# Rebalancing the long convolution and the yb remainder across TensorE, VectorE and GpSimd, with the second layer-norm statistic moved inside an output group

A Trainium2 kernel in raw Bass, reviewed for correctness before it was run.

## The reference

~~~python
import math
import jax, jax.numpy as jnp
from jax import lax
import numpy as np
D_MODEL = 2048
BATCH = 1
SEQ = 256
DEPTH = 2
PLE_DIM = 256
D_A = D_MODEL // 2
A_GROUPS = 8
CONV_A_WIDTH = 31
D_B = D_MODEL // 2
RG_HEADS = 8
RG_HEAD_DIM = D_B // RG_HEADS
CONV_B_WIDTH = 4
RG_C = 8.0
SB_HEADS = 16
SB_HEAD_DIM = D_MODEL // SB_HEADS
BLOCK_Q = 128
D_FF = 4 * D_MODEL
N_EVEN = (DEPTH + 1) // 2
N_ODD = DEPTH // 2
EPS = 1e-6
D_IN_REC = 2 * D_A + 2 * D_B
kernel_name = "hybrid_conformer_rglru_stickbreaking_trunk"
def rms_norm(x, g):
    xf = x.astype(jnp.float32)
    y = xf * lax.rsqrt(jnp.mean(xf * xf, axis=-1, keepdims=True) + EPS)
    return (y * g.astype(jnp.float32)).astype(x.dtype)
def layer_norm(x, g, b):
    xf = x.astype(jnp.float32)
    mu = jnp.mean(xf, axis=-1, keepdims=True)
    var = jnp.mean(jnp.square(xf - mu), axis=-1, keepdims=True)
    y = (xf - mu) * lax.rsqrt(var + EPS)
    return (y * g.astype(jnp.float32) + b.astype(jnp.float32)).astype(x.dtype)
def causal_depthwise_conv(x, w, b):
    k_width = w.shape[0]
    out = lax.conv_general_dilated(
        x, w[:, None, :].astype(x.dtype), window_strides=(1,), padding=[(k_width - 1, 0)],
        dimension_numbers=("NWC", "WIO", "NWC"), feature_group_count=x.shape[-1])
    return out + b
def rg_lru(x, w_a, b_a, w_x, b_x, lam):
    bsz, seq, ch = x.shape
    xh = x.reshape(bsz, seq, RG_HEADS, RG_HEAD_DIM)
    r = jax.nn.sigmoid(jnp.einsum("bshi,hij->bshj", xh, w_a).reshape(bsz, seq, ch) + b_a)
    i = jax.nn.sigmoid(jnp.einsum("bshi,hij->bshj", xh, w_x).reshape(bsz, seq, ch) + b_x)
    log_a = -RG_C * r.astype(jnp.float32) * jax.nn.softplus(-lam.astype(jnp.float32))
    a = jnp.exp(log_a)
    mult = jnp.sqrt(-jnp.expm1(2.0 * log_a))
    u = mult * (i * x).astype(jnp.float32)
    def combine(c1, c2):
        a1, u1 = c1
        a2, u2 = c2
        return a1 * a2, a2 * u1 + u2
    _, h = lax.associative_scan(combine, (a, u), axis=1)
    return h.astype(x.dtype)
def conv_recurrent_mixer(hn, w_in, conv_a_w, conv_a_b, ln_a_g, ln_a_b,
                         conv_b_w, conv_b_b, w_rg_a, b_rg_a, w_rg_x, b_rg_x, rg_lambda, w_out):
    u = hn @ w_in
    a_val, a_gate, xr, gr = jnp.split(u, [D_A, 2 * D_A, 2 * D_A + D_B], axis=-1)
    ya = a_val * jax.nn.sigmoid(a_gate)
    ya = causal_depthwise_conv(ya, conv_a_w, conv_a_b)
    ya = jax.nn.silu(layer_norm(ya, ln_a_g, ln_a_b))
    xr = causal_depthwise_conv(xr, conv_b_w, conv_b_b)
    yb = rg_lru(xr, w_rg_a, b_rg_a, w_rg_x, b_rg_x, rg_lambda) * jax.nn.gelu(gr)
    return jnp.concatenate([ya, yb], axis=-1) @ w_out
def stick_breaking_attention(q, k, v):
    bsz, nh, seq, dh = q.shape
    n_blocks = seq // BLOCK_Q
    scale = 1.0 / math.sqrt(dh)
    q_blocks = q.reshape(bsz, nh, n_blocks, BLOCK_Q, dh).transpose(2, 0, 1, 3, 4)
    key_pos = jnp.arange(seq)
    def one_block(args):
        q_blk, blk_idx = args
        z = jnp.einsum("bhqd,bhkd->bhqk", q_blk, k,
                       preferred_element_type=jnp.float32) * scale
        q_pos = blk_idx * BLOCK_Q + jnp.arange(BLOCK_Q)
        mask = key_pos[None, :] < q_pos[:, None]
        log_one_minus = jnp.where(mask, -jax.nn.softplus(z), 0.0)
        key_axis = log_one_minus.ndim - 1
        tail = lax.cumsum(log_one_minus, axis=key_axis, reverse=True) - log_one_minus
        log_w = jax.nn.log_sigmoid(z) + tail
        w = jnp.where(mask, jnp.exp(log_w), 0.0)
        return jnp.einsum("bhqk,bhkd->bhqd", w.astype(v.dtype), v)
    out = lax.map(one_block, (q_blocks, jnp.arange(n_blocks)))
    return out.transpose(1, 2, 0, 3, 4).reshape(bsz, nh, seq, dh)
def stick_breaking_mixer(hn, w_qkv, w_o):
    bsz, seq, _ = hn.shape
    qkv = hn @ w_qkv
    q, k, v = jnp.split(qkv, 3, axis=-1)
    to_heads = lambda t: t.reshape(bsz, seq, SB_HEADS, SB_HEAD_DIM).transpose(0, 2, 1, 3)
    o = stick_breaking_attention(to_heads(q), to_heads(k), to_heads(v))
    o = o.transpose(0, 2, 1, 3).reshape(bsz, seq, D_MODEL)
    return o @ w_o
def squared_relu_mlp(hn, w_up, w_down):
    return jnp.square(jax.nn.relu(hn @ w_up)) @ w_down
def setup_inputs(seed: int = 0) -> dict:
    key = jax.random.key(seed)
    ks = jax.random.split(key, 32)
    f32 = jnp.float32
    nrm = lambda k, shape, fan_in: jax.random.normal(k, shape, f32) * (fan_in ** -0.5)
    gain = lambda k, shape: 1.0 + 0.05 * jax.random.normal(k, shape, f32)
    small = lambda k, shape: 0.02 * jax.random.normal(k, shape, f32)
    a_c = jax.random.uniform(ks[16], (N_EVEN, D_B), f32, 0.9, 0.999)
    a0 = a_c ** (1.0 / RG_C)
    rg_lambda = jnp.log(a0) - jnp.log1p(-a0)
    return {
        "x": jax.random.normal(ks[0], (BATCH, SEQ, D_MODEL), f32),
        "p": jax.random.normal(ks[1], (DEPTH, BATCH, SEQ, PLE_DIM), f32),
        "norm_mix_g": gain(ks[2], (DEPTH, D_MODEL)),
        "norm_mlp_g": gain(ks[3], (DEPTH, D_MODEL)),
        "norm_ple_g": gain(ks[4], (DEPTH, D_MODEL)),
        "norm_f_g": gain(ks[5], (D_MODEL,)),
        "w_in_rec": nrm(ks[6], (N_EVEN, D_MODEL, D_IN_REC), D_MODEL),
        "conv_a_w": nrm(ks[7], (N_EVEN, CONV_A_WIDTH, D_A), CONV_A_WIDTH),
        "conv_a_b": small(ks[8], (N_EVEN, D_A)),
        "ln_a_g": gain(ks[9], (N_EVEN, D_A)),
        "ln_a_b": small(ks[10], (N_EVEN, D_A)),
        "conv_b_w": nrm(ks[11], (N_EVEN, CONV_B_WIDTH, D_B), CONV_B_WIDTH),
        "conv_b_b": small(ks[12], (N_EVEN, D_B)),
        "w_rg_a": nrm(ks[13], (N_EVEN, RG_HEADS, RG_HEAD_DIM, RG_HEAD_DIM), RG_HEAD_DIM),
        "b_rg_a": small(ks[14], (N_EVEN, D_B)),
        "w_rg_x": nrm(ks[15], (N_EVEN, RG_HEADS, RG_HEAD_DIM, RG_HEAD_DIM), RG_HEAD_DIM),
        "b_rg_x": small(ks[17], (N_EVEN, D_B)),
        "rg_lambda": rg_lambda,
        "w_out_rec": nrm(ks[18], (N_EVEN, D_A + D_B, D_MODEL), D_A + D_B),
        "w_qkv": nrm(ks[19], (N_ODD, D_MODEL, 3 * D_MODEL), D_MODEL),
        "w_o_attn": nrm(ks[20], (N_ODD, D_MODEL, D_MODEL), D_MODEL),
        "w_mlp_up": nrm(ks[21], (DEPTH, D_MODEL, D_FF), D_MODEL),
        "w_mlp_down": nrm(ks[22], (DEPTH, D_FF, D_MODEL), D_FF),
        "w_ple_proj": nrm(ks[23], (DEPTH, PLE_DIM, D_MODEL), PLE_DIM),
        "w_ple_gate": nrm(ks[24], (DEPTH, D_MODEL, D_MODEL), D_MODEL),
    }
def reference(x, p, norm_mix_g, norm_mlp_g, norm_ple_g, norm_f_g, w_in_rec, conv_a_w, conv_a_b,
              ln_a_g, ln_a_b, conv_b_w, conv_b_b, w_rg_a, b_rg_a, w_rg_x, b_rg_x, rg_lambda,
              w_out_rec, w_qkv, w_o_attn, w_mlp_up, w_mlp_down, w_ple_proj, w_ple_gate):
    h = x
    for i in range(DEPTH):
        j = i // 2
        hn = rms_norm(h, norm_mix_g[i])
        if i % 2 == 0:
            mix = conv_recurrent_mixer(hn, w_in_rec[j], conv_a_w[j], conv_a_b[j], ln_a_g[j], ln_a_b[j],
                                       conv_b_w[j], conv_b_b[j], w_rg_a[j], b_rg_a[j], w_rg_x[j],
                                       b_rg_x[j], rg_lambda[j], w_out_rec[j])
        else:
            mix = stick_breaking_mixer(hn, w_qkv[j], w_o_attn[j])
        h = h + mix
        h = h + squared_relu_mlp(rms_norm(h, norm_mlp_g[i]), w_mlp_up[i], w_mlp_down[i])
        gate = jax.nn.sigmoid(rms_norm(h, norm_ple_g[i]) @ w_ple_gate[i])
        h = h + (p[i] @ w_ple_proj[i]) * gate
    return rms_norm(h, norm_f_g)
_drawn_inputs = setup_inputs
def setup_inputs(seed=0):
    import zlib
    import numpy as np
    out = dict(_drawn_inputs(seed))
    spreads = {}
    factors = {'norm_ple_g': 7.326, 'conv_a_b': 3.157, 'ln_a_b': 6.832, 'b_rg_a': 52.824, 'b_rg_x': 29.04}
    for name, (base, spread) in spreads.items():
        noise = np.random.default_rng([zlib.crc32(name.encode()), seed]).standard_normal(out[name].shape)
        drawn = base * np.exp(spread * noise) if base else spread * noise
        out[name] = __import__('jax').numpy.asarray(drawn.astype(out[name].dtype))
    for name, factor in factors.items():
        out[name] = (out[name] * factor).astype(out[name].dtype)
    return out
~~~

## The kernel before

This version passed the check below.

Parts that the change does not touch are left out, as marked.

~~~python
from contextlib import ExitStack
import concourse.bass as bass
from concourse import mybir
P = 128
D = 2048
T = 256
DA = D // 2
DB = D // 2
CA = 31
CB = 4
DH = 128
NT = D // P
NG = D // T
NRAW = 4
NSPL = 8
EPS = 1e-6
PAD_A = CA - 1
PAD_B = CB - 1
XRP = PAD_B + T + 1
ALU = mybir.AluOpType
ACT = mybir.ActivationFunctionType
F32 = mybir.dt.float32
F32R = mybir.dt.float32r
AX_X = mybir.AxisListType.X
G_REC, C_REC = 0, 2
C_RG = 16
G_GLU, C_GLU = 8, 34
G_OUTB, C_OUTB = 16, 66
G_PLE0, C_PLE0 = 24, 82
G_OUTA, C_OUTA = 32, 87
G_MLP0, C_MLP0 = 40, 103
G_GATE0, C_GATE0 = 104, 359
G_QKV, C_QKV = 112, 391
G_PLE1, C_PLE1 = 136, 487
G_OUT1, C_OUT1 = 144, 492
G_MLP1, C_MLP1 = 152, 524
G_GATE1, C_GATE1 = 216, 780
CHUNKS = 812
H_MLP0, H_GATE0, H_OUT1, H_MLP1, H_GATE1 = 0, 32, 40, 48, 80
NDG = 22
TAPS_PE = (14, 14, 14, 12)
TAPS_POOL = 12
FIRSTS = CA - TAPS_POOL
def taps_upto(pair):
    return sum(TAPS_PE[:pair])
def steps_upto(pair):
    return sum(FIRSTS + CA - n for n in TAPS_PE[:pair])
NPROD = 5
def prod_slot(pair, k):
    return (pair * TAPS_POOL + k) % NPROD
def pool_adds(pair, k):
    return pair * (TAPS_POOL - 1) + max(k, 1)
LAM_STEPS = 17
OUT_PIECES = ((0, 2), (2, 6), (6, 11), (11, 16))
SUMMED = tuple(k for k in range(C_GLU + 17, C_PLE0, 2) if (k - C_GLU - 17) % 8 < 6)
def cuts(m):
    return m - sum(1 for k in SUMMED if k < m)
def sums(m):
    return sum(1 for k in SUMMED if k < m and k % NSPL == m % NSPL)
GAIN = 0
CONV_A_W = GAIN + 7 * NT
CONV_A_B = CONV_A_W + 8 * CA
LN_G = CONV_A_B + 8
LN_B = LN_G + 8
CONV_B_W = LN_B + 8
CONV_B_B = CONV_B_W + 8 * CB
RG_BA = CONV_B_B + 8
RG_BX = RG_BA + 8
LAMBDA = RG_BX + 8
NPAR = LAMBDA + 8
def trunk(nc, xT, pT, par, w_in, w_rg_a, w_rg_x, w_out, w_qkv, w_o, w_up, w_down, w_proj, w_gate, outT):
    with ExitStack() as ctx:
        def sb(name, shape, dt=F32):
            return ctx.enter_context(nc.sbuf_tensor(name, shape, dt))
        def sem(name):
            return ctx.enter_context(nc.semaphore(name))
        raw = sb("raw", [P, NRAW, 4, 256])
        spl = sb("spl", [P, NSPL, 4, 2, 256], F32R)
        h = sb("h", [P, NT, T])
        cross = sb("cross", [P, 2, T])
        tv = sb("tv", [P, 2, T])
        nacc = sb("nacc", [P, T])
# ... lines 83 to 94 left out
        XA = sb("XA", [P, NT, 2, T], F32R)
        with nc.sbuf_tensor("glu", [P, 8, PAD_A + T], F32) as glu, \
                nc.sbuf_tensor("xrp", [P, 2, XRP], F32) as xrp, \
                nc.sbuf_tensor("rest", [P, 8 * 2 * T - 8 * (PAD_A + T) - 2 * XRP], F32) as rest, \
                nc.sbuf_tensor("rg", [P, 8, 2, T], F32) as rg:
            prod = rest[:, 0:NPROD * T].rearrange("p (k n) -> p k n", k=NPROD)
        XB = sb("XB", [P, NT, 2, T], F32R)
        with nc.sbuf_tensor("qk0", [P, 2, 2, 2, T], F32R) as qk0, nc.sbuf_tensor("v0", [P, 2, 2, T], F32R) as v0, \
                nc.sbuf_tensor("te", [P, 2, 384], F32) as te:
            pass
        pp = sb("pp", [P, NT, T])
        with nc.sbuf_tensor("wrg", [P, 2, 4, 2, 256], F32R) as wrg:
            pass
        with nc.sbuf_tensor("mlt", [P, 8, T], F32) as mlt, nc.sbuf_tensor("dec", [P, 8, T], F32) as dec:
            pass
        with nc.sbuf_tensor("y", [P, 8, T], F32) as y, nc.sbuf_tensor("y2", [P, T], F32) as y2, \
                nc.sbuf_tensor("dg", [P, NDG, P], F32) as dg, nc.sbuf_tensor("ident", [P, P], F32) as ident:
# ... lines 112 to 117 left out
        ps = ctx.enter_context(nc.psum_tensor("ps", [P, 4, 512], F32))
        Z = ctx.enter_context(nc.psum_tensor("Z", [P, 2, 512], F32))
        O = ctx.enter_context(nc.psum_tensor("O", [P, 2, 512], F32))
# ... lines 121 to 174 left out
        rg_done = sem("rg_done")
        rg_act = sem("rg_act")
        rg_vec = sem("rg_vec")
        ln_part = sem("ln_part")
# ... lines 179 to 204 left out
        ple_done = sem("ple_done")
        yb_tiles = sem("yb_tiles")
        ya_tiles = sem("ya_tiles")
        lam_abs = sem("lam_abs")
# ... lines 209 to 227 left out
        def _(sp):
# ... lines 229 to 303 left out
            for i in range(4):
                load_group(C_GLU + 8 * i, 0, w_in[0], i * 256)
                load_group(C_GLU + 8 * i + 4, 0, w_in[0], i * 256 + DA)
            half_square(C_OUTB, w_out[0], DA)
            load_ple(C_PLE0, 0)
            half_square(C_OUTA, w_out[0], 0)
# ... lines 310 to 321 left out
            load_ple(C_PLE1, 1)
            square(C_OUT1, w_o[0])
            mlp(1, C_MLP1)
            square(C_GATE1, w_gate[1])
            for q, (t0, t1) in enumerate(OUT_PIECES):
                sp.wait_ge(out_ready, q + 1)
                sp.dma_start(outT[t0 * P:t1 * P, :].rearrange("(t p) n -> p t n", p=P),
                             h[:, t0:t1, :]).then_inc(stored, 16)
            sp.wait_ge(stored, 64)
        @block.gpsimd
        def _(pool):
            pool.memset(onesD[:, :], 1.0 / D)
            pool.memset(onesA[:, :], 1.0 / DA)
            pool.memset(epsb[:, :], EPS)
            pool.memset(y2[:, 0:P], 1.0)
            pool.memset(glu[:, :, 0:PAD_A], 0.0)
            pool.memset(xrp[:, :, 0:PAD_B], 0.0)
            pool.memset(tl[:, 0, 0:P], -1.0)
            pool.memset(tl[:, 1, 0:P], 1.0).then_inc(consts_ready, 1)
            pool.wait_ge(consts_ready, 1)
            pool.affine_select(out=tl[:, 0, P:2 * P], in_=tl[:, 0, 0:P], compare_op=ALU.is_ge, fill=0.0, base=0,
                               pattern=[[-1, P]], channel_multiplier=1)
            pool.affine_select(out=ident[:, :], in_=y2[:, 0:P], compare_op=ALU.is_equal, fill=0.0, base=0,
                               pattern=[[-1, P]], channel_multiplier=1)
            pool.affine_select(out=mask[:, :], in_=tl[:, 1, 0:P], compare_op=ALU.is_gt, fill=0.0, base=0,
                               pattern=[[1, P]], channel_multiplier=-1).then_inc(consts_ready, 1)
            for n, m in enumerate(SUMMED):
                pool.wait_ge(hi_ready, m + 1)
                w = spl[:, m % NSPL, :, :, :]
                pool.tensor_tensor(w[:, :, 1, :], raw[:, m % NRAW, :, :], w[:, :, 0, :].bitcast(F32),
                                   ALU.subtract).then_inc(lo_summed[m % NSPL], 16)
                pair, turn = n // 3, n % 3
                for k in range(max(1, turn * TAPS_POOL // 3), (turn + 1) * TAPS_POOL // 3):
                    pool.wait_ge(prod_ready, pair * TAPS_POOL + k + 1)
                    o = y[:, 2 * pair, :]
                    if k == 1:
                        pool.tensor_tensor(o, prod[:, prod_slot(pair, 0), :], prod[:, prod_slot(pair, 1), :],
                                           ALU.add).then_inc(pool_step, 1)
                    else:
                        pool.wait_ge(pool_step, pool_adds(pair, k - 1))
                        pool.tensor_tensor(o, o, prod[:, prod_slot(pair, k), :], ALU.add).then_inc(pool_step, 1)
            pool.wait_ge(att_tiles, 8)
            pool.memset(tl[:, 0, 0:P], 1.0).then_inc(ident_ready, 1)
            pool.wait_ge(ident_ready, 1)
            pool.affine_select(out=tl[:, 1, 0:P], in_=tl[:, 0, 0:P], compare_op=ALU.is_equal, fill=0.0, base=0,
                               pattern=[[-1, P]], channel_multiplier=1).then_inc(ident_ready, 1)
        @block.tensor
        def _(pe):
            def hi_product(b, m, q, o, x, kt, start, tokens_out):
                c, w = slice(o * P, (o + 1) * P), spl[:, m % NSPL, :, :, :]
                if tokens_out:
                    pe.matmul(ps[:, b + o, :], x[:, kt, 0, c], w[:, q, :, :], start=start, stop=False)
                else:
                    pe.matmul(ps[:, b + o, :], w[:, q, 0, c], x[:, kt, :, :], start=start, stop=False)
            def lo_product(b, m, q, o, x, kt, stop, tokens_out):
                c, w = slice(o * P, (o + 1) * P), spl[:, m % NSPL, :, :, :]
                if tokens_out:
                    return pe.matmul(ps[:, b + o, 0:256], x[:, kt, 1, c], w[:, q, 0, :], start=False, stop=stop)
                return pe.matmul(ps[:, b + o, 0:256], w[:, q, 1, c], x[:, kt, 0, :], start=False, stop=stop)
            def chunk(b, m, it, x, kt0, first, last, tokens_out=False, releases=1):
                lo_there(pe, m, it)
                for q in range(4):
                    for o in range(2):
                        hi_product(b, m, q, o, x, kt0 + q, first and q == 0, tokens_out)
                    for o in range(2):
                        mm = lo_product(b, m, q, o, x, kt0 + q, last and q == 3, tokens_out)
                mm.then_inc(chunk_used, releases)
            def whole(g, gi, m, it, x, tiles=None):
                b = 2 * (g % 2)
                if counts(g - 1, gi):
                    pe.wait_ge(sum_ready, gi + (g - 1))
                for j in range(4):
                    if tiles is not None:
                        pe.wait_ge(*tiles[j])
                    pe.wait_ge(hi_ready, it * 8 + (m + j + 1))
                    for q in range(4):
                        for o in range(2):
                            hi_product(b, m + j, q, o, x, 4 * j + q, j == 0 and q == 0, False)
                for j in range(4):
                    lo_there(pe, m + j, it)
                    for q in range(4):
                        for o in range(2):
                            mm = lo_product(b, m + j, q, o, x, 4 * j + q, j == 3 and q == 3, False)
                    mm.then_inc(chunk_used, 1)
            def three(g, o, w, x, start, stop):
# ... lines 407 to 409 left out
                return pe.matmul(out, w[1], x[0], start=False, stop=stop, skip_group_check=True)
            def small_gemm(g, m, x, tiles, rows, mid=None):
                pe.wait_ge(sum_ready, g - 1 if g == G_GLU else g - 2 if g - G_GLU < 3 else g - 3)
                for j, row in enumerate(rows):
# ... lines 414 to 509 left out
            def mlp(g, m, x, hid, f_in, norm, u):
                first_pair(g, m, x, after_res(f_in), lambda: stats(norm), sums=g - 2 if g == G_MLP0 else None)
                with pe.Fori(1, 4) as i:
                    for s in range(2):
# ... lines 514 to 573 left out
            def after_norm(g, m, x, f_in, norm, halves=False):
                first_pair(g, m, x, after_res(f_in), lambda: stats(norm))
                with pe.Fori(1, 3 if halves else 4) as i:
                    for s in range(2):
# ... lines 578 to 597 left out
            def rg_head(pair, j):
                if j == 0:
                    pe.wait_ge(xr_tiles, pair + 1)
                if pair >= 2:
                    pe.wait_ge(rg_act, pair - 1)
                B, x = (Z, O)[pair % 2][:, j, :], XB[:, 8 + 2 * pair + j, :, :]
                for a in range(2):
                    w = wrg[:, a, pair, :, j * P:(j + 1) * P]
                    for n, (wh, xh) in enumerate(((0, 0), (0, 1), (1, 0))):
                        mm = pe.matmul(B[:, a * T:(a + 1) * T], w[:, wh, :], x[:, xh, :], start=(a == 0 and n == 0),
                                       stop=(a == 1 and n == 2), skip_group_check=True)
                mm.then_inc(rg_done, 1)
            gemm(G_REC + 2, 0, 8, 0, XA, mid=lambda: stats(0))
            gemm(G_REC + 3, 0, 12, 0, XA, releases=3)
            gemm(G_REC + 4, 0, C_REC + 16, 0, XA)
            pe.wait_ge(lo_ready, C_RG + 2)
            rg_head(0, 0)
            rg_head(0, 1)
            gemm(G_REC + 5, 0, C_REC + 20, 0, XA)
            rg_head(1, 0)
            rg_head(1, 1)
            gemm(G_REC + 6, 0, C_REC + 24, 0, XA)
            rg_head(2, 0)
            rg_head(2, 1)
            gemm(G_REC + 7, 0, C_REC + 28, 0, XA)
            rg_head(3, 0)
            rg_head(3, 1)
            def conv(pair, part, parts):
                if part == 0 and pair == 0:
                    pe.wait_ge(rg_act, 7)
                if part == 0:
                    pe.wait_ge(glu_ready, pair + 1)
                if part == 0 and pair >= 2:
                    pe.wait_ge(conv_taken, pair - 1)
                n = TAPS_PE[pair]
                for k in range(part * n // parts, (part + 1) * n // parts):
                    tap = taps_upto(pair) + k
                    pe.wait_ge(dg_ready, tap + 1)
                    pe.matmul(O[:, pair % 2, 0:256], dg[:, tap % NDG, :], glu[:, bass.ds(pair * 2 + 1, 1), k:k + T],
                              start=(k == 0), stop=(k == n - 1), skip_group_check=True).then_inc(dg_used, 1)
            rows = (0, 4, 8, 12)
            small_gemm(G_GLU, C_GLU, XA, None, rows)
            small_gemm(G_GLU + 1, C_GLU + 4, XA, None, rows)
            for c in range(1, 4):
                small_gemm(G_GLU + 2 * c, C_GLU + 8 * c, XA, None, rows, None if c == 1 else lambda: conv(c - 2, 2, 3))
                small_gemm(G_GLU + 2 * c + 1, C_GLU + 8 * c + 4, XA, None, rows, lambda: conv(c - 1, 0, 3))
                conv(c - 1, 1, 3)
            def ln_mean(n):
                pe.wait_ge(ln_part, n)
                pe.matmul(Z[:, 0, 0:256], onesA[:, :], nacc[:, :], start=True, stop=True).then_inc(ln_stat, 1)
            mids = {0: lambda: conv(2, 2, 3), 4: lambda: ln_mean(1)}
            for s in range(NG):
                if s == 6:
                    ln_mean(2)
                small_gemm(G_OUTB + s, C_OUTB + 2 * s, XB, [(yb_tiles, 1), (yb_tiles, 1)], (8, 12), mids.get(s))
                if s < 4:
                    conv(3, s, 4)
            ple(G_PLE0, C_PLE0, 0, range(8))
            for s in range(NG):
                small_gemm(G_OUTA + s, C_OUTA + 2 * s, XB, [(ya_tiles, 1), (ya_tiles, 2)], (0, 4))
            mlp(G_MLP0, C_MLP0, XA, XB, 8, 1, 0)
            after_norm(G_GATE0, C_GATE0, XA, 16, 2)
            def pair(s, i, first):
                g, m = G_QKV + 3 * s, C_QKV + 12 * s
                if first:
                    first_pair(g, m, XB, after_res(24), lambda: stats(3, columns=True))
                else:
                    gemm(g, i * 6, m, i * 3, XB)
                    gemm(g + 1, i * 6, m + 4, i * 3, XB, mid=lambda: suffix_sums(s - 1, i))
                gemm(g + 2, i * 6, m + 8, i * 3, XB, tokens_out=True,
                     mid=None if first else lambda: values(s - 1, i, (s - 1) % 2))
                scores(s, i, s)
            pair(0, 0, True)
            pair(1, 0, False)
            with pe.Fori(1, 4) as i:
                pair(0, i, False)
                pair(1, i, False)
            ple(G_PLE1, C_PLE1, 1, range(8))
            suffix_sums(7, 0)
            square(G_OUT1, C_OUT1, XA, [(att_tiles, 2 * j + 2) for j in range(4)], lambda: values(7, 0, 1))
            mlp(G_MLP1, C_MLP1, XB, XA, 32, 4, 32)
            after_norm(G_GATE1, C_GATE1, XB, 40, 5, halves=True)
            last_stats()
        @block.scalar
        def _(act):
            def copy(out, in_, scale=1.0):
                return act.activation(out, in_, ACT.Copy, scale=scale)
            def split(m, it=0):
                if m < CHUNKS:
                    act.wait_ge(raw_landed[m % NRAW], it * (16 * 8 // NRAW) + 16 * (m // NRAW + 1))
                    if counts(m - NSPL + 1, it):
                        act.wait_ge(chunk_used, it * 8 + (m - NSPL + 1))
                    copy(spl[:, m % NSPL, :, 0, :], raw[:, m % NRAW, :, :]).then_inc(hi_ready, 1)
            def period(m, it, k=4):
                for q in range(k):
                    split(m + NSPL + q, it)
# ... lines 694 to 822 left out
            def square_x(k):
                act.activation(pp[:, 4 * k:4 * k + 4, :], h[:, 4 * k:4 * k + 4, :], ACT.Square).then_inc(sq_ready, 2)
            for half in range(2):
                act.wait_ge(x_landed[half], 16)
# ... lines 827 to 843 left out
            def round_x(c):
                act.wait_ge(xr_step, c * 9 + 9)
                copy(XB[:, bass.ds(c * 2 + 8, 2), 0, :], pp[:, bass.ds(c * 2, 2), :]).then_inc(xr_hi, 1)
            def gelu_gate(c):
                act.wait_ge(gr_scaled, c + 1)
                act.activation(pp[:, bass.ds(c * 2 + 8, 2), :], tv[:, :, :], ACT.Gelu_apprx_tanh).then_inc(gr_ready, 1)
            def head_sigmoids(pair):
                act.wait_ge(rg_done, pair * 2 + 2)
                for j in range(2):
                    for a, bias in enumerate((RG_BA, RG_BX)):
                        r = act.activation(rg[:, 2 * pair + j, a, :], (Z, O)[pair % 2][:, j, a * T:(a + 1) * T],
                                           ACT.Sigmoid, bias=par_col(2 * pair + bias + j))
                r.then_inc(rg_act, 1)
            def rec_pair(c):
                m = C_REC + NSPL + 8 * c
# ... lines 859 to 891 left out
            def rg_sqrt(half):
                act.activation(small[:, 3, 0:1], epsb[:, :], ACT.Sqrt)
                act.wait_ge(rg_vec, (2, 9)[half])
                v = mlt[:, 4 * half:4 * half + 4, :]
                act.activation(v, v, ACT.Sqrt).then_inc(rg_act, 1)
            def rg_exp(half):
                act.wait_ge(lam_chain, LAM_STEPS)
                act.wait_ge(rg_act, (2, 7)[half])
                for t in range(4 * half, 4 * half + 4):
                    r = act.activation(dec[:, t, :], rg[:, t, 0, :], ACT.Exp, scale=nlamc[:, t:t + 1])
                r.then_inc(rg_act, 1)
            def rg_tanh(half):
                for t in range(4 * half, 4 * half + 4):
                    r = act.activation(mlt[:, t, :], rg[:, t, 0, :], ACT.Tanh, scale=lamc[:, t:t + 1])
                r.then_inc(rg_act, 1)
            def glu_gate(c):
                act.wait_ge(sum_ready, G_GLU + 2 * c + 2)
# ... lines 909 to 944 left out
            def tap_matrices(pair, part, parts):
                n = TAPS_PE[pair]
                for k in range(part * n // parts, (part + 1) * n // parts):
                    tap = taps_upto(pair) + k
# ... lines 949 to 960 left out
            def glu_pair(c):
                for q in range(8):
# ... lines 963 to 966 left out
                    if c == 1 and q == 4:
                        act.wait_ge(rg_vec, 12)
                        copy(XB[:, 8:16, 0, :], pp[:, 0:8, :]).then_inc(rg_act, 1)
                glu_gate(c)
            act.wait_ge(rg_vec, 11)
# ... lines 972 to 974 left out
            def ple_out(g, m, layer, units):
                for u in units:
                    if u == 0:
                        act.wait_ge(sum_ready, g)
                    act.wait_ge(*((ple_done, 7 * layer + u + 1) if u < 7 else (chunk_used, m + 5)))
                    copy(pp[:, 2 * u:2 * u + 2, :], ps[:, (g + u) % 4, :]).then_inc(sum_ready, 1)
            def ln_silu(k):
                act.wait_ge(ln_vec, 3 + k)
# ... lines 983 to 985 left out
            def ln_round(k):
                act.wait_ge(ln_act, 3 + 2 * k)
                copy(XB[:, 4 * k:4 * k + 4, 0, :], y[:, 4 * k:4 * k + 4, :]).then_inc(ln_act, 1)
            for s in range(NG):
                if s < 4:
# ... lines 991 to 993 left out
                for q in range(2):
                    split(C_OUTB + 2 * s + q + NSPL)
                    if 1 <= 2 * s + q < 7:
                        products(3, 2 * s + q - 1)
# ... lines 998 to 1010 left out
            for s in range(NG):
                period(C_OUTA + 2 * s, 0, 2)
                residual((sum_ready, G_OUTA + s + 1), None, 2 * s, 1, XA)
            mlp(G_MLP0, C_MLP0, 0, H_MLP0, 1, XB, 2, XA)
            gates(G_GATE0, C_GATE0, 0, H_GATE0, 2, 3, XB)
            def soft_abs(pr, i):
                act.wait_ge(z_ready, i * 2 + (pr + 1))
# ... lines 1018 to 1071 left out
            period(C_PLE1 + 2, 0, 3)
            out_groups(G_OUT1, C_OUT1, H_OUT1, 4, XB, {
                4: lambda: out_round(7, 0)})
            mlp(G_MLP1, C_MLP1, 32, H_MLP1, 4, XA, 5, XB)
            gates(G_GATE1, C_GATE1, 8, H_GATE1, 5, 6, None)
            last_gate(G_GATE1 + 7, 6)
        @block.vector
        def _(dve):
            def split(m, it=0):
                if m < CHUNKS and m not in SUMMED:
                    dve.wait_ge(hi_ready, it * 8 + (m + 1))
                    s = spl[:, m % NSPL, :, :, :]
                    dve.tensor_tensor(s[:, :, 1, :], raw[:, m % NRAW, :, :], s[:, :, 0, :].bitcast(F32),
                                      ALU.subtract).then_inc(lo_ready, 1)
            def split_rg(j):
                m = C_RG + j
                dve.wait_ge(hi_ready, m + 1)
                s = wrg[:, j, :, :, :]
                dve.tensor_tensor(s[:, :, 1, :], raw[:, m % NRAW, :, :], s[:, :, 0, :].bitcast(F32),
                                  ALU.subtract).then_inc(lo_ready, 1)
            def period(m, it, k=4):
                for q in range(k):
                    split(m + NSPL + q, it)
            def group(g, gi, m, it, first=False, later=0, steps={}):
# ... lines 1096 to 1103 left out
                take_sum(g, gi)
            def lo_of(X, t0, n, v):
                return dve.tensor_tensor(X[:, bass.ds(t0, n), 1, :], v, X[:, bass.ds(t0, n), 0, :].bitcast(F32),
                                         ALU.subtract)
            def take_sum(g, gi, out=None):
                b = 2 * (g % 2)
# ... lines 1110 to 1133 left out
            def res_los(f, t0, n, X):
                dve.wait_ge(res_hi, f + 1)
                for j in range(2):
                    r = dve.scalar_tensor_tensor(
                        out=X[:, bass.ds(t0 + j, 1), 1, :], in0=h[:, bass.ds(t0 + j, 1), :], scalar=gain(n, t0 + j),
                        in1=X[:, bass.ds(t0 + j, 1), 0, :].bitcast(F32), op0=ALU.mult, op1=ALU.subtract)
                r.then_inc(res_tiles, 1)
            def add_h(hidx, t0):
# ... lines 1142 to 1148 left out
            def up(g, gi, m, it, u, t0, hid, norm_n=None, first=False):
# ... lines 1150 to 1155 left out
                dve.wait_ge(up_hi, u + 1)
                lo_of(hid, t0, 2, tv[:, :, :]).then_inc(up_tiles, 1)
                dve.wait_ge(up_tiles, u + 1)
            def down(g, gi, m, it, hidx, t0, first=False, later=0, steps={}):
# ... lines 1160 to 1162 left out
            def gate(g, gi, m, it, k, f, hidx, t0, n, X, norm_n=None, first=False):
# ... lines 1164 to 1170 left out
                dve.wait_ge(gate_sig, k + 1)
                dve.tensor_tensor(tv[:, :, :], tv[:, :, :], pp[:, bass.ds(t0, 2), :], ALU.mult).then_inc(gate_mul, 1)
                dve.wait_ge(gate_mul, k + 1)
                add_h(hidx, t0)
# ... lines 1175 to 1220 left out
            def last_gate(g, f):
                for o in range(2):
# ... lines 1223 to 1231 left out
                    dve.wait_ge(half_sig, o + 1)
                    dve.tensor_tensor(v, v, pp[:, t, :], ALU.mult).then_inc(half_step, 1)
                    dve.wait_ge(half_step, 2 + o)
                    dve.tensor_tensor(h[:, t, :], h[:, t, :], v, ALU.add).then_inc(half_h, 1)
# ... lines 1236 to 1253 left out
            for half in range(2):
# ... lines 1255 to 1257 left out
                dve.tensor_tensor(s[:, :, 1, :], raw[:, 0, 2 * half:2 * half + 2, :], s[:, :, 0, :].bitcast(F32),
                                  ALU.subtract).then_inc((first_lo, lo_ready)[half], 1)
            split(1)
            for k in range(1, 4):
# ... lines 1262 to 1265 left out
            def fold_x(k):
                dve.wait_ge(sq_ready, 2 * k + 2)
                if k > 1:
                    dve.wait_ge(sq_folded, k - 1)
                dve.tensor_tensor(pp[:, 0:4, :], pp[:, 0:4, :], pp[:, 4 * k:4 * k + 4, :], ALU.add).then_inc(sq_folded, 1)
            xr = xrp[:, :, PAD_B:PAD_B + T]
            split(8)
# ... lines 1273 to 1278 left out
            dve.wait_ge(sq_folded, 3)
            dve.tensor_tensor(pp[:, 0:2, :], pp[:, 0:2, :], pp[:, 2:4, :], ALU.add).then_inc(sq_folded, 1)
            split(11)
            dve.wait_ge(sq_folded, 4)
            dve.tensor_tensor(nacc[:, :], pp[:, 0, :], pp[:, 1, :], ALU.add).then_inc(sq_folded, 12)
            def short_conv(c):
                for n in range(2 * CB):
# ... lines 1286 to 1288 left out
                    x, w = xrp[:, j, k:k + T].unsqueeze(1), par_col(t * CB + (CONV_B_W + k))
                    o = pp[:, bass.ds(t, 1), :]
                    if k == 0:
                        r = dve.tensor_scalar(o, x, w, par_col(t + CONV_B_B), ALU.mult, ALU.add)
# ... lines 1293 to 1299 left out
            def x_rest(c):
                dve.wait_ge(xr_hi, c + 1)
                lo_of(XB, c * 2 + 8, 2, pp[:, bass.ds(c * 2, 2), :]).then_inc(xr_tiles, 1)
            def gate_value(c):
                take_sum(G_REC + 1, c * 2)
# ... lines 1305 to 1371 left out
            def rg_input(half):
                dve.wait_ge(rg_act, (2, 7)[half])
                v = i_[:, part(half), :]
                dve.tensor_tensor(v, v, pp[:, part(half), :], ALU.mult).then_inc(rg_vec, 1)
            def rg_decay(half):
                dve.wait_ge(rg_act, (4, 9)[half])
                d = dec[:, part(half), :]
                dve.tensor_tensor(r_[:, part(half), :], d, d, ALU.mult).then_inc(rg_vec, 1)
# ... lines 1380 to 1384 left out
            def rg_drive(half):
                dve.wait_ge(rg_act, (5, 10)[half])
                dve.wait_ge(rg_vec, (3, 9)[half])
                v = i_[:, part(half), :]
# ... lines 1389 to 1394 left out
            def rg_out(half):
                dve.wait_ge(rg_vec, (5, 11)[half])
                dve.tensor_tensor(pp[:, part(half), :], r_[:, part(half), :],
                                  pp[:, 4 * half + 8:4 * half + 12, :], ALU.mult).then_inc(rg_vec, 1)
            rec_pair(3)
            split(C_REC + NSPL + 28)
# ... lines 1401 to 1434 left out
            split(C_GLU + NSPL + 4)
            glu_gate(0, lambda: split(C_GLU + NSPL + 5))
            split(C_GLU + NSPL + 6)
            split(C_GLU + NSPL + 7)
            def conv(pair, q):
                a = pair % 2 * T
                first, second = Z[:, 0, a:a + T], Z[:, 1, a:a + T]
                base, on_pe = steps_upto(pair), TAPS_PE[pair]
                def seconds(n):
                    return n * (CA - on_pe) // FIRSTS
# ... lines 1445 to 1454 left out
                    if seconds(n + 1) > seconds(n):
                        j = seconds(n)
                        x = glu[:, 2 * pair + 1, on_pe + j:on_pe + j + T]
                        w = par_col(pair * (2 * CA) + (CONV_A_W + CA + on_pe + j))
                        if j == 0:
                            r = dve.tensor_scalar(second, x, w, par_col(pair * 2 + (1 + CONV_A_B)), ALU.mult, ALU.add)
                        else:
                            n0 = max(k for k in range(n) if seconds(k + 1) > seconds(k))
                            dve.wait_ge(conv_step, base + n0 + 1 + j)
                            r = dve.scalar_tensor_tensor(out=second, in0=x, scalar=w, in1=second,
                                                         op0=ALU.mult, op1=ALU.add)
                        r.then_inc(conv_step, 1)
                if q == 7:
                    dve.wait_ge(conv_step, steps_upto(pair + 1))
            def conv_end(pair):
                dve.wait_ge(dg_used, taps_upto(pair + 1))
                a = pair % 2 * T
                dve.tensor_copy(y[:, 2 * pair + 1, :], Z[:, 1, a:a + T]).then_inc(conv_mixed, 1)
                dve.wait_ge(pool_step, pool_adds(pair, TAPS_POOL - 1))
                first = y[:, 2 * pair, :]
                dve.tensor_tensor(first, first, Z[:, 0, a:a + T], ALU.add).then_inc(conv_mixed, 1)
                dve.wait_ge(conv_mixed, 2 * pair + 2)
                second = y[:, 2 * pair + 1, :]
                dve.tensor_tensor(second, second, O[:, pair % 2, 0:256], ALU.add).then_inc(conv_taken, 1)
                dve.wait_ge(conv_taken, pair + 1)
                for t in (2 * pair, 2 * pair + 1):
                    if t == 0:
                        continue
                    a = y[:, 0, :] if t == 1 else nacc[:, :]
                    if t > 1:
                        dve.wait_ge(ln_sum, t - 1)
                    r = dve.tensor_tensor(nacc[:, :], a, y[:, t, :], ALU.add)
                    r.then_inc(*((ln_sum, 1) if t < 7 else (ln_part, 1)))
            def glu_pair(c):
                for q in range(8):
                    conv(c - 1, q)
                    split(C_GLU + NSPL + 8 * c + q)
                    if q == 3:
                        glu_value(c)
                        if c >= 2:
                            conv_end(c - 2)
                    if c == 1 and q == 6:
                        dve.wait_ge(rg_act, 11)
                        lo_of(XB, 8, 8, pp[:, 0:8, :]).then_inc(yb_tiles, 1)
                glu_gate(c)
            for c in range(1, 4):
                glu_pair(c)
            def add_small(g, m, t0):
                dve.wait_ge(chunk_used, m + 2)
                ht = h[:, bass.ds(t0, 2), :]
                dve.tensor_tensor(ht, ht, ps[:, g % 4, :].rearrange("p (o n) -> p o n", o=2), ALU.add).then_inc(sum_ready, 1)
            def tree(out):
                dve.tensor_tensor(dec[:, 0:4, :], dec[:, 0:4, :], dec[:, 4:8, :], ALU.add).then_inc(ln_sum, 1)
                dve.wait_ge(ln_sum, 7)
                dve.tensor_tensor(dec[:, 0:2, :], dec[:, 0:2, :], dec[:, 2:4, :], ALU.add).then_inc(ln_sum, 1)
                dve.wait_ge(ln_sum, 8)
                dve.tensor_tensor(out, dec[:, 0, :], dec[:, 1, :], ALU.add).then_inc(ln_part, 1)
            for s in range(NG):
                for q in range(2):
                    if s < 4:
                        conv(3, 2 * s + q)
                    if s == 6 and q == 0:
                        dve.wait_ge(ln_act, 2)
                        dve.reciprocal(nacc[:, :], nacc[:, :]).then_inc(ln_vec, 1)
                        dve.wait_ge(ln_vec, 2)
                        for k in range(2):
                            yk = y[:, 4 * k:4 * k + 4, :]
                            dve.tensor_tensor(yk, yk, bcast(nacc[:, :], 4), ALU.mult).then_inc(ln_vec, 1)
                    split(C_OUTB + 2 * s + q + NSPL)
                    if s == 4 and q == 0:
                        dve.wait_ge(ln_stat, 1)
                        dve.tensor_tensor(y[:, :, :], y[:, :, :], bcast(Z[:, 0, 0:256], 8), ALU.subtract).then_inc(ln_vec, 1)
                        dve.wait_ge(ln_act, 1)
                        tree(nacc[:, :])
                add_small(G_OUTB + s, C_OUTB + 2 * s, 2 * s)
                if s == 1:
                    conv_end(2)
                if s == 3:
                    conv_end(3)
            for k in range(2):
                dve.wait_ge(ln_act, 4 + 2 * k)
                lo_of(XB, 4 * k, 4, y[:, 4 * k:4 * k + 4, :]).then_inc(ya_tiles, 1)
            period(C_PLE0, 0, 5)
            dve.wait_ge(ln_vec, 4)
            clear(1)
            for s in range(NG):
# ... lines 1541 to 1544 left out
                residual(8 + s, 2 * s, 1, XA)
            mlp(G_MLP0, C_MLP0, 0, H_MLP0, 1, XB, 16, 2, XA)
            gates(G_GATE0, C_GATE0, 0, 24, H_GATE0, 2, 3, XB)
            z = Z[:, :, 0:384]
            def keep_earlier_keys(done):
# ... lines 1550 to 1558 left out
            def soft_rest(pr, i):
                dve.wait_ge(soft_hi, i * 2 + (pr + 1))
                dve.tensor_tensor(ws[:, :, 1, :], tl[:, :, :], ws[:, :, 0, :].bitcast(F32),
                                  ALU.subtract).then_inc(soft_split, 1)
            def weights_cut(pr, i):
                dve.wait_ge(logw_ready, i * 2 + (pr + 1))
# ... lines 1565 to 1568 left out
            def weights_rest(pr, i):
                dve.wait_ge(w_hi, i * 2 + (pr + 1))
                dve.tensor_tensor(ws[:, :, 1, :], tl[:, :, :], ws[:, :, 0, :].bitcast(F32),
                                  ALU.subtract).then_inc(w_split, 1)
            def out_rest(pr, i):
                dve.wait_ge(o_hi, i * 2 + (pr + 1))
                lo_of(XA, i * 4 + 2 * pr, 2, O[:, :, 0:256]).then_inc(att_tiles, 1)
            def qkv(part, s, i, first=False):
                g, m = G_QKV + 3 * s + part, C_QKV + 12 * s + 4 * part
# ... lines 1578 to 1602 left out
                X = vv[s] if part == 2 else qk[s][:, part, :, :, :]
                lo_of(X, 0, 2, tv[:, :, :]).then_inc(qk_split, 1)
                dve.wait_ge(qk_split, i * 6 + (3 * s + part + 1))
            for s in range(2):
# ... lines 1607 to 1618 left out
            period(C_PLE1 + 2, 0, 3)
            out_groups(G_OUT1, C_OUT1, H_OUT1, 32, 4, XB, {
                4: lambda: out_rest(7, 0)})
            mlp(G_MLP1, C_MLP1, 32, H_MLP1, 4, XA, 40, 5, XB)
            gates(G_GATE1, C_GATE1, 8, 48, H_GATE1, 5, 6, None)
            last_gate(G_GATE1 + 7, 55)
# ... lines 1625 to 1634 left out
def kernel(x, p, norm_mix_g, norm_mlp_g, norm_ple_g, norm_f_g, w_in_rec, conv_a_w, conv_a_b, ln_a_g, ln_a_b,
# ... lines 1636 to 1652 left out
    aps = {k: nc.dram_tensor(f"in_{k}", v.shape, mybir.dt.from_np(v.dtype), kind="ExternalInput").ap()
           for k, v in ins.items()}
    out = nc.dram_tensor("outT", (D, T), F32, kind="ExternalOutput").ap()
# ... lines 1656 to 1659 left out
~~~

## The change

The change evens out engine load in the conv/recurrent mixer. TensorE takes fewer long-convolution taps (13, 12, 12, 12), and VectorE picks up the rest through the existing step formulas. The low part of the recurrent output `yb` moves from VectorE to GpSimd, in two halves placed after the product sums of conv pairs 0 and 1. TensorE waits for each half separately. The second layer-norm matmul is issued in the middle of output group 6 instead of before it, so TensorE has work while the statistic is prepared.

~~~diff
--- before.py
+++ after.py
@@ -37,9 +37,9 @@
 G_GATE1, C_GATE1 = 216, 780
 CHUNKS = 812
 H_MLP0, H_GATE0, H_OUT1, H_MLP1, H_GATE1 = 0, 32, 40, 48, 80
 NDG = 22
-TAPS_PE = (14, 14, 14, 12)
+TAPS_PE = (13, 12, 12, 12)
 TAPS_POOL = 12
 FIRSTS = CA - TAPS_POOL
 def taps_upto(pair):
     return sum(TAPS_PE[:pair])
@@ -359,8 +359,13 @@
                                            ALU.add).then_inc(pool_step, 1)
                     else:
                         pool.wait_ge(pool_step, pool_adds(pair, k - 1))
                         pool.tensor_tensor(o, o, prod[:, prod_slot(pair, k), :], ALU.add).then_inc(pool_step, 1)
+                if n in (2, 5):
+                    t = 4 * (n // 3)
+                    pool.wait_ge(rg_act, 11)
+                    pool.tensor_tensor(XB[:, t + 8:t + 12, 1, :], pp[:, t:t + 4, :],
+                                       XB[:, t + 8:t + 12, 0, :].bitcast(F32), ALU.subtract).then_inc(yb_tiles, 1)
             pool.wait_ge(att_tiles, 8)
             pool.memset(tl[:, 0, 0:P], 1.0).then_inc(ident_ready, 1)
             pool.wait_ge(ident_ready, 1)
             pool.affine_select(out=tl[:, 1, 0:P], in_=tl[:, 0, 0:P], compare_op=ALU.is_equal, fill=0.0, base=0,
@@ -644,13 +649,11 @@
                 conv(c - 1, 1, 3)
             def ln_mean(n):
                 pe.wait_ge(ln_part, n)
                 pe.matmul(Z[:, 0, 0:256], onesA[:, :], nacc[:, :], start=True, stop=True).then_inc(ln_stat, 1)
-            mids = {0: lambda: conv(2, 2, 3), 4: lambda: ln_mean(1)}
+            mids = {0: lambda: conv(2, 2, 3), 4: lambda: ln_mean(1), 6: lambda: ln_mean(2)}
             for s in range(NG):
-                if s == 6:
-                    ln_mean(2)
-                small_gemm(G_OUTB + s, C_OUTB + 2 * s, XB, [(yb_tiles, 1), (yb_tiles, 1)], (8, 12), mids.get(s))
+                small_gemm(G_OUTB + s, C_OUTB + 2 * s, XB, [(yb_tiles, 1), (yb_tiles, 2)], (8, 12), mids.get(s))
                 if s < 4:
                     conv(3, s, 4)
             ple(G_PLE0, C_PLE0, 0, range(8))
             for s in range(NG):
@@ -1492,11 +1495,8 @@
                     if q == 3:
                         glu_value(c)
                         if c >= 2:
                             conv_end(c - 2)
-                    if c == 1 and q == 6:
-                        dve.wait_ge(rg_act, 11)
-                        lo_of(XB, 8, 8, pp[:, 0:8, :]).then_inc(yb_tiles, 1)
                 glu_gate(c)
             for c in range(1, 4):
                 glu_pair(c)
             def add_small(g, m, t0):
~~~

## The check

The check is the build for the chip, then a run in the instruction-level simulator with its race detector on. The run must end, and the outputs must be finite and agree with the reference within bounds. The ways it can end:

A. it passes
B. a data race: two accesses to the same memory (SBUF, PSUM or DRAM) that nothing orders, a PSUM bank conflict among them
C. a semaphore race: a wait that different increments can meet, or an increment or clear that is not ordered with a wait and can change what the wait sees
D. deadlock or hang: instructions wait on each other for ever, whether the build finds the cycle, the simulator stops, or the run times out
E. NaN or inf turns up in an output or on the way
F. wrong values: finite, but they differ from the reference by more than the check allows
G. a read of memory that was never written or still holds another tile's data, or an access out of bounds
H. the build refuses the kernel: no space, an operand or instruction that the hardware rules do not allow, or a check of the builder such as low-precision accumulation
I. the chip stops the program with an error

## The review, before the run

**yb remainder on GpSimd (most risk).** `SUMMED` is 51, 53, 55, 59, 61, 63, 67, 69, 71, 75, 77, 79, so `n in (2, 5)` are chunks 55 and 63. `t` is 0 then 4. The two operations cover `pp` 0:4 and 4:8 and `XB` 8:12 and 12:16, which match rows 8 and 12.

- Inputs: Pool waits `rg_act` 11. ACT makes that increment on the copy into `XB[:, 8:16, 0, :]`, after its own `act.wait_ge(rg_vec, 12)`. So the high part and `pp` are both complete.
- Overlay: `glu`+`xrp`+`rest` is 4096 floats, so `rg` lies exactly on `XB` 8:16 and the new low part lands on the input-gate half of `rg`. VectorE's scans read that half. `rg_out(1)` waits `rg_vec` 11 and looks like the twelfth increment, so Pool is ordered behind those reads through ACT. The TensorE head reads come earlier, through `rg_done`.
- `prod` is 1280 floats inside `rest` (1288) and does not reach tile 8.
- Readers: TensorE waits `(yb_tiles, 1)` and `(yb_tiles, 2)`. In the code shown, Pool is the only incrementer and increments exactly twice. `ya_tiles` already uses this form with two rows.
- Next writer of `pp` 0:8: `ple_out` waits `sum_ready` 24. That follows `add_small`, `chunk_used`, and a TensorE that has passed `yb_tiles` 2.
- The removed VectorE wait: VectorE's `y` writes, which overlay `mlt`, are still ordered behind ScalarE's writes of `mlt` by the earlier `rg_drive` waits.

**Deadlock at the new Pool wait.** ACT's `glu_pair(1)` splits chunk 50+q and makes the `rg_act` 11 copy at q=4. Chunk 55 is split at q=5. Pool has already waited `hi_ready` 56, so `rg_act` 11 has been reached. The second half needs pair 1's products and chunk 63. ACT's split of 63 needs `chunk_used` 56, well before chunk 66, where OUTB begins. No cycle.

**Tap counts.** `CA - on_pe` becomes 18, 19, 19, 19 against `FIRSTS` = 19, so `seconds` advances by at most one per step. Pair 3 already ran the 19/19 case. For 18, `seconds(1)`=0 and `seconds(2)`=1, so j=0 falls at n=1 and initialises `second`. The wait `base + n0 + 1 + j` equals n0+1 firsts plus j seconds. `steps_upto` uses the same tuple. The last read of `glu` ends at 30+256 = 286, its width.

**`dg` ring.** There are 22 slots. Pair starts move from 0, 14, 28, 42 to 0, 13, 25, 37. Reuse waits, a fixed 22 back, therefore ask for earlier TensorE taps than before. Thirds for 12 taps are 4, 4, 4, and for 13 they are 4, 4, 5. `conv_end` waits `taps_upto(pair + 1)`, which follows. The body of `tap_matrices` uses `taps_upto`.

**`ln_mean(2)` as a mid.** The mid hook already runs `ln_mean(1)` at s=4. `ln_part` 2 comes from VectorE's `tree` at s=4. To reach the mid of s=6, TensorE needs the s=2 group taken and chunk 78. The high parts of 78 and 79 are made at s=2, and 79's low part is Pool's n=11. None of these waits on `ln_stat` 2, so VectorE's `ln_act` 2 wait at s=6 cannot close a loop. VectorE's read of `Z[:, 0]` precedes `tree`, so the bank is quiet. `nacc` is inverted only after `ln_act` 2.

**Rules and numerics.** Pool's subtraction has the same dtypes as its existing chunk remainder: F32 inputs and F32R output, all in SBUF with no PSUM operand. The convolution sum is only redistributed.

The least trusted place is the GpSimd write into `XB` 8:16, because it puts the write on another engine behind a chain through `rg_vec` and `rg_act`, and part of the recurrent code is not shown. The visible waits close it.

A 0.87, B 0.05, C 0.01, D 0.03, E 0.005, F 0.02, G 0.005, H 0.01, I 0.00

Forecast: A.

## The result

The version passed the check. It also gave the right result on a Trainium2 chip.

## An earlier try

An earlier version of this change deadlocked:

~~~text
DeadlockException: Deadlock detected!
simulate(): machine quiescent with 12 timeline(s) still parked — deadlock:
  core 0 I-12962: parked on SemWait { wait: SyncWait { sync_type: semaphore, id: 155, ant_name: Some("conv_step"), wait_mode: sem_ge_imm, wait_value: Some(152), wait_reg: None }, receive_overhead_ns: 11 }
  core 0 I-15765: parked on DeviceAcquire { device: Engine { engine: Pool, component: WAIT_STAGE }, role: OTHER, parts: DeviceParts { mask: 65535, mode: 0 } }
  core 0 I-1719: parked on SemWait { wait: SyncWait { sync_type: semaphore, id: 194, ant_name: Some("att_tiles"), wait_mode: sem_ge_imm, wait_value: Some(8), wait_reg: None }, receive_overhead_ns: 35 }
  core 0 I-1721: parked on DeviceAcquire { device: Engine { engine: Pool, component: WAIT_STAGE }, role: OTHER, parts: DeviceParts { mask: 65535, mode: 0 } }
  core 0 I-266: parked on SemWait { wait: SyncWait { sync_type: semaphore, id: 105, ant_name: Some("lo_ready"), wait_mode: sem_ge_imm, wait_value: Some(70), wait_reg: None }, receive_overhead_ns: 0 }
  core 0 I-3491: parked on DeviceAcquire { device: Engine { engine: PE, component: WAIT_STAGE }, role: OTHER, parts: DeviceParts { mask: 65535, mode: 0 } }
[cut]
~~~

From that version to this one:

~~~diff
--- before.py
+++ after.py
@@ -32,19 +32,19 @@
 G_GATE0, C_GATE0 = 104, 359
 G_QKV, C_QKV = 112, 391
 G_PLE1, C_PLE1 = 136, 487
 G_OUT1, C_OUT1 = 144, 492
 G_MLP1, C_MLP1 = 152, 524
 G_GATE1, C_GATE1 = 216, 780
 CHUNKS = 812
 H_MLP0, H_GATE0, H_OUT1, H_MLP1, H_GATE1 = 0, 32, 40, 48, 80
 NDG = 22
-TAPS_PE = (13, 12, 12, 11)
+TAPS_PE = (13, 12, 12, 12)
 TAPS_POOL = 12
 FIRSTS = CA - TAPS_POOL
 def taps_upto(pair):
     return sum(TAPS_PE[:pair])
 def steps_upto(pair):
     return sum(FIRSTS + CA - n for n in TAPS_PE[:pair])
 NPROD = 5
 def prod_slot(pair, k):
     return (pair * TAPS_POOL + k) % NPROD
~~~

## Which parts matter

Each of these was run through the same check:

- the change without its part at lines 41 to 41 (from `TAPS_PE = (14, 14, 14, 12)`) of the kernel before: passed the check
- the change without its part at lines 363 to 363 (from `pool.wait_ge(att_tiles, 8)`) of the kernel before: deadlocked ("DeadlockException: Deadlock detected! / simulate(): machine quiescent with 18 timeline(s) still parked — deadlock: /   core 0 I-12869: parked on SemWait { wait: SyncWait { sync_type: semaphore, id: 104, ant_name: Some("hi_ready"), wait_mode: sem_ge_imm, wait_value: Some(75), wait_reg: None }, receive_overhead_ns: 7 }")
- the change without its part at lines 1496 to 1498 (from `if c == 1 and q == 6:`) of the kernel before: failed with a data race ("RaceCondition: Single-core race (core 0) / WRITE(XB) without proper synchronization with prior op WRITE(XB) which is DVE instruction #203, but this WRITE is only synchronized with DVE instructions through #181. / Prior Instruction I-12636 : DVE TensorTensor wait:S[rg_act]>=11 out=[dt.float32r@XB_set+4352:[[8192, 128], [512, 8], [1, 256]]] in=[dt.float32@pp_set:[[4096, 128], [1, 2048]], dt.float32@XB_set+4096:[[8192, 128], [512, 8], [1, 256]]] op=AluOpType.subtract  update:S[yb_tiles]++1")

## Why

**The tap counts carry the only fault shown in the history.** VectorE paces the second channel's steps against 19 first-channel steps through `return n * (CA - on_pe) // FIRSTS`. The guard `if seconds(n + 1) > seconds(n):` emits one step however far the count moves. With (13, 12, 12, 12) the second channel owes 18, 19, 19 and 19 steps, none above 19, so every step is emitted.

The earlier try had 11 for pair 3, so that pair owed 20. `seconds(18)` is 360 // 19 = 18 and `seconds(19)` is 20. At n = 18 only j = 18 is emitted, and j = 19 (tap 30) never is. The formula for `steps_upto` gives 37 + 38 + 38 + 39 = 152, while one step is missing.

The waiter is VectorE at `dve.wait_ge(conv_step, steps_upto(pair + 1))`, reached when q is 7. The missing increment belongs earlier in code order on the same engine, inside the same pair. Nothing later can supply it. The tool reports exactly `conv_step` with `wait_value: Some(152)`. Changing 11 to 12 was the only edit, and it ended the deadlock.

The change without its tap-count part also passes. The old counts owe 17, 17, 17 and 19, so the new split is not needed for correctness. For the step count, it has to stay within the bound.

**With VectorE's block gone, GpSimd must make the remainder.** TensorE waits `[(yb_tiles, 1), (yb_tiles, 2)]` in the output groups. Without the Pool part nothing in the printed code increments `yb_tiles`, and the run deadlocks. The reported wait, `hi_ready` 75, fits VectorE's split of chunk 74. Its high part waits on ScalarE for `chunk_used` 67, which means TensorE using chunk 66, the first chunk of the first output group. That group comes before any of this in TensorE's order and stops on `yb_tiles`. The body of `small_gemm` is partly left out, so the last link is read from its arguments.

**With GpSimd making it, VectorE's block has to go.** Keeping VectorE's `lo_of(XB, 8, 8, pp[:, 0:8, :])` as well gives a reported race, WRITE against WRITE on `XB`. Both writers wait for `rg_act` 11, and in the reported pair nothing orders one write against the other. Removing the VectorE block leaves one writer and two increments.

**The Pool write against older data.** `XB` tiles 8 to 15 lie over `rg`. Pool's `pool.wait_ge(rg_act, 11)` follows ScalarE's copy, which follows `act.wait_ge(rg_vec, 12)`. That chain orders both the reads of `rg` and the values in `pp`. Without that wait the order would rest on Pool's `hi_ready` wait and ScalarE's instruction order, part of which is not printed (not run).

**No cycle at Pool's new wait.** Pool reaches it after chunk 55, and ScalarE's copy sits at q = 4 of `glu_pair(1)`, ahead of that chunk if its splits use VectorE's numbering. In the deadlocked earlier try a wait on `att_tiles` 8 was parked, which fits Pool having left its loop with both new operations done.

**The second statistic.** `ln_mean(2)` needs `ln_part` 2 from `tree` during s = 4. By its chunk numbers TensorE's group at s = 6 uses chunks 78 and 79, split at s = 2, so moving the matmul inside the group adds no wait back onto itself.

**Not settled.** No run isolates the `mids` hunk or the second count of 2 for `yb_tiles`. The `dg` ring under the new counts is shown safe only by the whole version passing.

## On a chip

A simulator pass leaves the real engine timing open; here the chip run also gave the right result. The Trainium skill's SBUF page says a VectorE instruction with two SBUF inputs contends with a GpSimd instruction that reads SBUF, so moving the remainder to GpSimd may cost time, and no timing is shown.

## The review in hindsight

The forecast was right. The step that decided it is "so `seconds` advances by at most one per step", because that bound is precisely what the earlier try broke with 20 steps against 19. The review worked the 18-step case with real values of n and j instead of trusting `steps_upto`, which agrees with the tuple whether or not the steps are emitted.

The `yb_tiles` count was also well placed: two increments from one engine matched two waits, and the left-out-part runs bear on it: one deadlocks when the increments are missing, and one races when the old writer stays.

One thing left unsaid is the margin. The review called the GpSimd write the least trusted place and settled the tap tuple by the bound. Three of the four pairs now sit exactly at the limit of 19, and in any of those three one tap fewer on TensorE would owe 20 steps, as pair 3 did when the earlier try hung. The review printed 19 against 19 but did not say that there was no slack.

## What to carry to other kernels

When work is interleaved with a rule such as `n * A // B` and emits one item per change, check that A does not exceed B for every setting; a jump of two drops an item, and a wait computed from the total can then hang. Count the items emitted separately from the total that the wait expects. When a write moves to another engine, confirm that the old writer is gone and that the new increments match every reader's wait, since runs here show a race for the one slip and a deadlock for the other.
